# Two-layer trunk with HGRN, S5, windowed attention and mixture of experts

A Trainium2 kernel in Tile, and a series of changes to it. Each change is traced through the code, then its result is given.

The kernel runs two layers over 512 tokens of width 1024: layer 0 mixes with HGRN and S5, layer 1 with attention, and each then runs 16 experts. `hilo` splits fp32 operands into a rounded `hi` on the scalar engine and a remainder `lo` on the vector or gpsimd engine, and `mm3` accumulates three matmuls in PSUM. `Stream` loads weight units of [128, 2048], splits each into two chunks and hands them out by `get`; raw units not placed in `rx`, splits and many activations share tag `u`. In layer 1 `weave` interleaves the steps of `attention` with `attention_side`, which projects the second query half and multiplies finished attention columns by output weights. Tile orders reads behind the writes that the code issued earlier, so the calling order of the two generators decides what a read sees.

## The inputs

The reference program's inputs, by name, type and shape:

~~~text
x: float32 [1, 512, 1024]
hgrn_lb_logits: float32 [3, 512]
ev_w_in: float32 [1, 1024, 2560]
ev_a_norm: float32 [1, 512]
ev_s5_a_re: float32 [1, 32, 64]
ev_s5_a_im: float32 [1, 32, 64]
ev_s5_log_dt: float32 [1, 32]
ev_s5_b_re: float32 [1, 32, 64, 16]
ev_s5_b_im: float32 [1, 32, 64, 16]
ev_s5_c_re: float32 [1, 32, 16, 64]
ev_s5_c_im: float32 [1, 32, 16, 64]
ev_s5_d: float32 [1, 512]
ev_s5_w_glu: float32 [1, 512, 1024]
ev_w_out: float32 [1, 1024, 1024]
od_w_in: float32 [1, 1024, 1536]
od_sinks: float32 [1, 8]
od_w_out: float32 [1, 1024, 1024]
ln1_g: float32 [2, 1024]
ln1_b: float32 [2, 1024]
moe_w_group: float32 [2, 1024, 4]
moe_b_group: float32 [2, 4]
moe_w_expert: float32 [2, 1024, 16]
moe_b_expert: float32 [2, 16]
moe_w_gate_up: float32 [2, 16, 1024, 512]
moe_w_down: float32 [2, 16, 256, 1024]
ln2_g: float32 [2, 1024]
ln2_b: float32 [2, 1024]
~~~

## The kernel

This version passes the check below. Parts that the changes do not touch are left out, as marked.

~~~python
from contextlib import ExitStack
import concourse.bass as bass
import concourse.tile as tile
from concourse import mybir
from concourse.masks import make_identity
F32 = mybir.dt.float32
F32R = mybir.dt.float32r
BF = mybir.dt.bfloat16
I32 = mybir.dt.int32
U8 = mybir.dt.uint8
AF = mybir.ActivationFunctionType
ALU = mybir.AluOpType
AX = mybir.AxisListType
PSUM = bass.MemoryType.PSUM
DRAM = bass.MemoryType.DRAM
MUL, ADD, SUB = ALU.mult, ALU.add, ALU.subtract
L = 512
D = 1024
KD = D // 128
NT = L // 128
ALPHA = 4.0 ** 0.25
NEXP = 16
NOV = 7
NTILE = NEXP + NOV
NUNIT = 13
AHEAD = 6
HGY = 7
PSP = ()
YB = 1, 2, 2, 3, 2
NTMP = 64
NPREP = 8
NFIRST = 4
SPT = 1
PRE = 3
NSP = 2
EARLY = 8
OUTP = False
XQ, HQ = 2, 0
QCS = 0, 1
QD0, QD1, WO0, WO1 = 3, 1.2, 44, 1.6
RINT = 12582912.0
ALL = slice(None)
def blk(i, n=128):
    return slice(i * n, (i + 1) * n)
def weave(main, *sides):
    wait = [0] * len(sides)
    done = [False] * len(sides)
    def poke(i):
        while wait[i] <= 0 and not done[i]:
            try:
                wait[i] = next(sides[i])
            except StopIteration:
                done[i] = True
    for _ in main:
        for i in range(len(sides)):
            wait[i] -= 1
            poke(i)
    for i in range(len(sides)):
        for _ in (sides[i] if not done[i] else ()):
            pass
def run_all(gen):
    for _ in gen:
        pass
class Ops:
    def __init__(self, alloc):
        self.alloc, self.ops = alloc, []
    def __call__(self, fn, *ins, out=None):
        self.ops.append([fn, ins, out, None])
        return len(self.ops) - 1
# ... lines 70 to 91 left out
class Stream:
    def __init__(self, T):
# ... lines 94 to 97 left out
        self.pool = lambda c: False
    def add(self, load, extra=False):
        self.units.append((load, extra))
        return 2 * (len(self.units) - 1)
    def load_upto(self, u, extra=True):
        lim = len(self.units) if self.limit is None else self.limit
        while self.nl < min(u + 1, lim):
            load, can = self.units[self.nl]
            T = self.T
            ex = extra and can and T.rx is not None and self.inx < 4
            t = T.rx.tile([128, 2048], F32, name="rx") if ex else T.unit(F32)
            self.inx += ex
            load(t)
            self.raw[self.nl] = t, ex
            self.nl += 1
    def split_upto(self, c):
        lim = 2 * (len(self.units) if self.limit is None else self.limit)
        while self.ns < min(c + 1, lim):
            u, h = divmod(self.ns, 2)
            self.load_upto(u + self.ahead_load)
            t = self.T.unit(F32R).rearrange("p (s f) -> p s f", s=2)
            src = self.raw[u][0][:, blk(h, 1024)]
            self.T.hilo(src, t[:, 0], t[:, 1], self.pool(self.ns))
            self.hl[self.ns] = t
            if h == 1:
                self.inx -= self.raw.pop(u)[1]
            self.ns += 1
    def get(self, c, ahead=None):
        self.split_upto(c + (self.ahead_split if ahead is None else ahead))
        t = self.hl.pop(c)
        return t[:, 0], t[:, 1]
class Trunk:
    def __init__(self, tc, ctx, ins, out, dbg=None):
        self.tc, self.nc, self.I, self.out, self.dbg = tc, tc.nc, ins, out, dbg or {}
        pool = lambda name, **k: ctx.enter_context(tc.tile_pool(name=name, **k))
# ... lines 133 to 138 left out
    def dump(self, name, ap):
        if name in self.dbg:
            self.nc.gpsimd.dma_start(self.dbg[name], ap)
    def acc(self):
        return self.ps.tile([128, 512], F32, name="acc", bufs=4)
    def sd(self):
        return self.ps.tile([128, 512], F32, name="sd", bufs=2)
    def tp(self):
        return self.ps.tile([128, 512], F32, name="tp", bufs=2)
    def unit(self, dt):
        return self.up.tile([128, 2048], dt, name="u")
    def unit4(self, dt=F32R):
        return self.unit(dt).rearrange("p (k t) -> p k t", k=4)
    def hilo(self, src, hi, lo, pool=False):
        self.nc.scalar.copy(hi, src)
        (self.nc.gpsimd if pool else self.nc.vector).tensor_sub(lo, src, hi)
    def mm3(self, ps, ah, al, bh, bl, start, stop):
        nc = self.nc
        nc.tensor.matmul(ps, ah, bh, start=start, stop=False)
        nc.tensor.matmul(ps, ah, bl, start=False, stop=False)
        nc.tensor.matmul(ps, al, bh, start=False, stop=stop)
# ... lines 160 to 164 left out
    def consts(self):
        nc, c = self.nc, self.cst
        self.idf = c.tile([128, 128], F32, name="idf")
        make_identity(nc, self.idf)
        self.eps_ln = c.tile([128, 1], F32, name="epsln")
        nc.vector.memset(self.eps_ln, 1e-5)
        self.eps_rms = c.tile([128, 1], F32, name="epsrms")
        nc.vector.memset(self.eps_rms, 1e-6)
        self.x1d = self.dr.tile([L, D], F32, name="x1d")
        self.x2d = self.dr.tile([L, D], F32, name="x2d")
        self.yd = self.dr.tile([L, D], F32, name="yd")
    def consts2(self):
        nc, c = self.nc, self.cst
        self.lt = c.tile([128, 128], BF, name="lt")
        self.iof = c.tile([128, 128], F32, name="iof")
        f = c.tile([128, 128], F32, name="ltf")
# ... lines 181 to 184 left out
        self.onesf = c.tile([128, 128], F32, name="onesf")
        nc.gpsimd.memset(self.onesf, 1.0)
        self.ones = c.tile([128, 128], BF, name="ones")
        nc.gpsimd.memset(self.ones, 1.0)
        nc.gpsimd.iota(self.iof, pattern=[[1, 128]], base=0, channel_multiplier=0,
                       allow_small_or_imprecise_dtypes=True)
        iop = c.tile([128, 1], F32, name="iop")
        nc.gpsimd.iota(iop, pattern=[[0, 1]], base=0, channel_multiplier=1,
                       allow_small_or_imprecise_dtypes=True)
        bid = c.tile([128, 4], F32, name="bid")
        nc.gpsimd.iota(bid, pattern=[[128, 4]], base=-8192, channel_multiplier=0,
                       allow_small_or_imprecise_dtypes=True)
        self.Q = c.tile([128, 8, 5], BF, name="Q")
        nc.gpsimd.tensor_copy(self.Q[:, :, 0], iop.to_broadcast([128, 8]))
        nc.gpsimd.tensor_copy(self.Q[:, :, 1].rearrange("p (a k) -> p a k", k=2), bid.unsqueeze(2).to_broadcast([128, 4, 2]))
        self.io16 = c.tile([128, 4, 4], F32, name="io16")
        nc.gpsimd.tensor_copy(self.io16, self.iof[:, 0:4].unsqueeze(1).to_broadcast([128, 4, 4]))
        self.rm8 = c.tile([128, 16, 8], F32, name="rm8")
        nc.gpsimd.memset(self.rm8, 1.0)
        nc.gpsimd.memset(self.rm8[:, :, 0:1], 0.0)
        self.one16 = c.tile([128, 16], F32, name="one16")
        nc.gpsimd.memset(self.one16, 1.0)
    def lnparams(self, g, b, q):
        nc = self.nc
        gt = self.mo.tile([128, D], F32, name="lng", bufs=1)
        bt = self.mo.tile([128, D], F32, name="lnb", bufs=1)
        q.dma_start(gt, g.rearrange("(o d) -> o d", o=1).to_broadcast([128, D]))
        q.dma_start(bt, b.rearrange("(o d) -> o d", o=1).to_broadcast([128, D]))
        self.lnp = gt, bt
    def rsqrt_steps(self, z, var, n, pool, eps=1e-5):
        V = self.nc.vector
        t = lambda nm, dt=F32: pool.tile([128, n], dt, name="rq" + nm, bufs=4)
        h, m, y = t("h"), t("m"), t("i", I32)
        V.tensor_scalar(h, var, eps, 0.5, op0=ADD, op1=MUL)
        yield 1
        V.tensor_scalar(y, h.bitcast(I32), -0.5, float(0x5f3759df - 0x400000 - 0x80000000), op0=MUL, op1=ADD)
        y = y.bitcast(F32)
        for i in range(3):
            yield 1
            V.tensor_mul(m, y, y)
            yield 1
            V.tensor_mul(m, m, h)
            yield 1
            V.scalar_tensor_tensor(z, m, -1.5, y, op0=ADD, op1=MUL)
            y = z
    def rsqrt(self, var, n, pool, eps=1e-5):
        z = pool.tile([128, n], F32, name="rqy", bufs=4)
        run_all(self.rsqrt_steps(z, var, n, pool, eps))
        return z
    def ln_stats(self, st, r, h):
        self.nc.vector.bn_stats(st[:, h, :], r[:, blk(h, 512)])
    def ln_center(self, st, r, mv):
        nc = self.nc
        nc.vector.bn_aggr(mv, st)
        for h in range(2):
            s = blk(h, 512)
            nc.vector.scalar_tensor_tensor(r[:, s], r[:, s], mv[:, 0:1], self.lnp[0][:, s], op0=SUB, op1=MUL)
    def ln_scale(self, r, rs, how):
        nc = self.nc
        for h, e in enumerate(how):
# ... lines 245 to 250 left out
    def plan(self):
# ... lines 252 to 254 left out
            def f(t):
                sp.dma_start(t.rearrange("p (k f) -> p k f", k=n),
                             w[r0:r0 + n * 128, c0:c0 + cols].rearrange("(k p) f -> p k f", p=128))
            return f
        c = self.c = {}
        def group(name, w, c0):
            c[name] = st.add(rows4(w, 0, c0))
            st.add(rows4(w, 512, c0))
# ... lines 263 to 275 left out
        def experts(layer):
            gu, dn = I["moe_w_gate_up"][layer], I["moe_w_down"][layer]
            c[f"moe{layer}"] = 2 * len(st.units)
            def unit(f):
                st.add(f, extra=True)
            unit(rows4(gu[0], 0, 0))
            for e in range(NEXP):
                unit(rows4(gu[e], 512, 0))
                if e + 1 < NEXP:
                    unit(rows4(gu[e + 1], 0, 0))
                unit(rows4(dn[e], 0, 0, 2, 1024))
# ... lines 287 to 289 left out
        def kv(u):
            def f(t):
                v = t.rearrange("p (k m f) -> p k m f", k=4, m=2)
                for m in range(2):
                    sp.dma_start(v[:, :, m, :], I["od_w_in"][0][u * 512:(u + 1) * 512, 768 * m + 512:768 * m + 768]
                                 .rearrange("(k p) f -> p k f", p=128))
            return f
        c["kv"] = st.add(kv(0))
        st.add(kv(1))
        group("qc", w, 0)
        group("qd", w, 768)
        w = I["od_w_out"][0]
        def od_rows(m, h):
            def f(t):
                v = t.rearrange("p (k f) -> p k f", k=4)
                for b in range(2):
                    r0 = m * 512 + b * 256
                    sp.dma_start(v[b * 64:(b + 1) * 64], I["od_w_out"][0][r0:r0 + 256, blk(h, 512)].rearrange("(i p) f -> p i f", p=64))
            return f
        for m in range(2):
            c[f"wo1{m}"] = st.add(od_rows(m, 0))
            st.add(od_rows(m, 1))
        experts(1)
    def xk(self, k, s):
        return self.xh[k // 4][:, k % 4, s], self.xl[k // 4][:, k % 4, s]
    def chunk(self, c, ahead=None):
        hi, lo = self.st.get(c, ahead)
        f = lambda t: t.rearrange("p (k f) -> p k f", k=2)
        return f(hi), f(lo)
    def tok(self, c0, evac, sel):
        ac = [self.acc() for _ in range(4)]
        for c in range(4):
            hi, lo = self.chunk(c0 + c)
            for j in range(4):
                for kk in range(2):
                    k = 2 * c + kk
                    ah, al = self.xk(k, sel(j))
                    self.mm3(ac[j], ah, al, hi[:, kk], lo[:, kk], k == 0, k == 7)
                if c == 3:
                    evac(j, ac[j])
                yield
    def feat(self, c0, evac):
        ac = [self.acc() for _ in range(4)]
        for c in range(4):
            hi, lo = self.chunk(c0 + c)
            for j in range(4):
                for kk in range(2):
                    k = 2 * c + kk
                    bh, bl = self.xk(k, ALL)
                    self.mm3(ac[j], hi[:, kk, blk(j)], lo[:, kk, blk(j)], bh, bl, k == 0, k == 7)
                if c == 3:
                    evac(j, ac[j])
                yield
    def new_xT(self):
        self.xh = [self.unit4() for _ in range(2)]
        self.xl = [self.unit4() for _ in range(2)]
    def put_xT(self, src, tt):
        for h in range(2):
            self.hilo(self.transpose4(src, h), self.xh[h][:, :, blk(tt)], self.xl[h][:, :, blk(tt)])
    def even(self, x):
        nc, tc, I = self.nc, self.tc, self.I
        with ExitStack() as es:
            pj = es.enter_context(tc.tile_pool(name="pj", bufs=1))
            e5 = es.enter_context(ExitStack())
            self.s5 = e5.enter_context(tc.tile_pool(name="s5", bufs=1))
# ... lines 355 to 367 left out
            V = pj.tile([128, NT, 512], F32, name="V")
            U = pj.tile([128, 16, 4, 2, 16], F32, name="U")
            F = pj.tile([128, 4, 512], F32, name="F")
            Q = pj.tile([128, 4, 512], F32, name="Q")
            G = pj.tile([128, NT, 512], F32, name="G")
# ... lines 373 to 382 left out
            def values():
# ... lines 384 to 388 left out
                W = [self.chunk(c["v"] + i, 1 - i) for i in range(2)]
# ... lines 390 to 396 left out
                for i in range(2, 4):
                    W = self.chunk(c["v"] + i)
# ... lines 399 to 416 left out
            def main():
                yield from self.feat(c["q"], lambda j, a: nc.scalar.activation(Q[:, j, :], a, AF.Silu))
                yield from self.feat(c["f"], lambda j, a: nc.scalar.activation(F[:, j, :], a, AF.Sigmoid))
                decay = self.hgrn_f(F, Q, pj)
                for _ in self.tok(c["g"], lambda j, a: nc.scalar.activation(G[:, j, :], a, AF.Silu), lambda j: blk(j)):
                    next(decay, None)
                    yield
                run_all(decay)
# ... lines 425 to 429 left out
            self.hg = es.enter_context(tc.tile_pool(name="hg", bufs=1))
# ... lines 431 to 435 left out
    def hgrn_bounds(self, pj):
        nc, s5 = self.nc, self.s5
        V, lg = nc.vector, self.lbl
        mx = s5.tile([128, 4], F32, name="lbm")
# ... lines 440 to 446 left out
        lb = self.lb = s5.tile([128, 4], F32, name="lb")
        V.tensor_mul(lb, lg[:, 0, :], mx)
        om = self.om = s5.tile([128, 4], F32, name="lbo")
        V.tensor_scalar(om, lb, -1.0, 1.0, op0=MUL, op1=ADD)
        self.dec = pj.tile([128, 4, 8], F32, name="dec")
    def hgrn_f(self, F, Q, pj):
        nc, V = self.nc, self.nc.vector
        A, B = [self.unit(F32).rearrange("p (h t) -> p h t", h=4) for _ in range(2)]
# ... lines 455 to 475 left out
    def hgrn_main(self, V, G):
        nc, hg, I = self.nc, self.hg, self.I
        ng = hg.tile([128, 512], F32, name="ng")
        nc.gpsimd.dma_start(ng, I["ev_a_norm"].to_broadcast([128, 512]))
        cmf = hg.tile([128, 128], F32, name="cmf")
# ... lines 481 to 484 left out
        cm = hg.tile([128, 4, 128], U8, name="cm")
        nc.gpsimd.tensor_copy(cm, cmf.unsqueeze(1).to_broadcast([128, 4, 128]))
        atm, ktz = [], []
        for i in range(2):
            a = hg.tile([128, 4, 128], F32, name=f"atm{i}")
            nc.gpsimd.memset(a, 0.0)
            atm.append(a)
            k = hg.tile([128, 2, 4, 128], F32, name=f"ktz{i}")
            nc.gpsimd.memset(k, 0.0)
            ktz.append(k)
        zb = hg.tile([1, 512], BF, name="zb")
        nc.gpsimd.memset(zb, 0.0)
        S = []
        for h in range(4):
            z = hg.tile([128, 128], F32, name=f"S{h}", bufs=3)
# ... lines 500 to 502 left out
        ms = self.ms = hg.tile([128, NT, 4], F32, name="ms")
# ... lines 504 to 517 left out
        for tt in range(NT):
            k, a = ktz[tt % 2], atm[tt % 2]
            prev = []
            for hh in range(2):
# ... lines 522 to 526 left out
                for c in range(2):
                    for h in (2 * hh, 2 * hh + 1):
# ... lines 529 to 532 left out
                        ns = hg.tile([128, 128], F32, name=f"S{h}", bufs=3)
# ... lines 534 to 549 left out
            sq = hg.tile([128, 512], F32, name="sq", bufs=2)
# ... lines 551 to 573 left out
    def s5_first(self):
        nc, s5, I = self.nc, self.s5, self.I
        self.a16 = []
        for nm in ("re", "im"):
            t = s5.tile([16, 2, 64], F32, name="a" + nm)
            nc.sync.dma_start(t, I["ev_s5_a_" + nm][0].rearrange("(g r) p -> r g p", g=2))
            self.a16.append(t)
        self.ld = s5.tile([16, 2], F32, name="ld")
        nc.sync.dma_start(self.ld, I["ev_s5_log_dt"][0].rearrange("(g r) -> r g", g=2))
    def s5_loads(self):
# ... lines 584 to 586 left out
        for nm in ("re", "im"):
            t = s5.tile([128, 16, 16], F32, name="b" + nm)
# ... lines 589 to 592 left out
        for nm in ("re", "im"):
            cn = s5.tile([128, 2, 2, 64], F32, name="cn" + nm)
# ... lines 595 to 597 left out
        self.lgt = s5.tile([12, 128], F32, name="lblg")
        q.dma_start(self.lgt, I["hgrn_lb_logits"].rearrange("r (h k) -> (r h) k", h=4))
        self.dsk = s5.tile([128, 512], F32, name="dsk")
        q.dma_start(self.dsk, I["ev_s5_d"].to_broadcast([128, 512]))
    def s5_clear(self):
        G, s5 = self.nc.gpsimd, self.s5
        self.EPs = [[s5.tile([128, 4, 5, 2, 16], F32, name=f"EP{j}{i}") for i in range(2)] for j in range(2)]
        self.VT = [s5.tile([128, 4, 4, 2, 16], F32, name=f"VT{i}") for i in range(2)]
        self.MM = s5.tile([128, 4, 4, 32], F32, name="MM")
        self.R4 = s5.tile([128, 4, 128], F32, name="R4")
        self.H = [s5.tile([128, 4, 128], F32, name=f"H{i}") for i in range(2)]
        self.BB = [s5.tile([128, 16, 2, 16], F32, name=f"BB{i}") for i in range(2)]
# ... lines 610 to 613 left out
    def s5_consts(self):
        G, s5 = self.nc.gpsimd, self.s5
        self.dp = s5.tile([128, 16, 2, 16], F32, name="dp")
        G.tensor_copy(self.dp.rearrange("c r g n -> c g r n"), self.dsk.rearrange("c (g r n) -> c g r n", g=2, n=16))
        self.rm = s5.tile([128, 512], F32, name="dsk")
        G.memset(self.rm, 1.0)
        G.memset(self.rm.rearrange("p (c t) -> p c t", t=64)[:, :, 0:1], 0.0)
    def s5_transposes(self):
# ... lines 622 to 624 left out
        self.lbl = s5.tile([128, 3, 4], F32, name="lbl")
        nc.scalar.copy(self.lbl, tp[:, 64:76].rearrange("p (r h) -> p r h", r=3))
        self.C = []
        for i in range(2):
# ... lines 629 to 631 left out
            c = s5.tile([128, 16, 16], F32, name=f"c{i}")
            nc.scalar.copy(c, tp[:, :256].rearrange("p (r n) -> p r n", n=16))
            self.C.append(c)
    def s5_prep(self):
        nc, s5, I = self.nc, self.s5, self.I
        V = nc.vector
        lb16 = s5.tile([16, 2, 64], F32, name="dtb")
# ... lines 639 to 642 left out
        par = s5.tile([128, 3, 16], F32, name="par")
# ... lines 644 to 646 left out
        def kept():
            n[0] += 1
            return s5.tile([128, 16], F32, name=f"p{n[0]}")
        ops = Ops(lambda: s5.tile([128, 16], F32, name="ptmp", bufs=NTMP))
        def tt(a, b, op, out=None):
            return ops(lambda o, a, b: V.tensor_tensor(o, a, b, op=op), a, b, out=out)
# ... lines 653 to 656 left out
        def stt(a, s, b, op0, op1, out=None):
            return ops(lambda o, a, b: V.scalar_tensor_tensor(o, a, s, b, op0=op0, op1=op1), a, b, out=out)
# ... lines 659 to 698 left out
        def cmul(a, b, o=(None, None)):
            return (tt(tt(a[0], b[0], MUL), tt(a[1], b[1], MUL), SUB, o[0]),
                    tt(tt(a[0], b[1], MUL), tt(a[1], b[0], MUL), ADD, o[1]))
# ... lines 702 to 705 left out
        self.pw = [s5.tile([128, 16, 4], F32, name=f"pw{i}") for i in range(2)]
# ... lines 707 to 727 left out
    def s5_inner(self):
# ... lines 729 to 731 left out
        tmp = s5.tile([128, 16, 16], F32, name="btmp")
        for nm, x, y, op in (("re", self.fr, self.fi, SUB), ("im", self.fi, self.fr, ADD)):
            o = s5.tile([128, 16, 16], F32, name="cn" + nm)
# ... lines 735 to 741 left out
    def s5_tables(self):
# ... lines 743 to 746 left out
        x1, x2 = [s5.tile([128, 16, 32], F32, name=n) for n in ("g1", "g2")]
# ... lines 748 to 762 left out
    def s5_powers(self, x, q, k0, n, nm):
# ... lines 764 to 767 left out
        t = [s5.tile([128, 4, 4, 16], F32, name=i)[:, :, :n] for i in ("btmp", "bre", "bim", "pt")]
# ... lines 769 to 772 left out
    def s5_inputs(self, q):
        G = self.nc.gpsimd
# ... lines 775 to 781 left out
    def s5_outputs(self, q):
        G, EP = self.nc.gpsimd, self.EPs[q % 2]
# ... lines 784 to 791 left out
    def s5_batches(self, U):
        nc, s5, I = self.nc, self.s5, self.I
        Vv = nc.vector
        big = lambda nm: s5.tile([128, 4, 128], F32, name=nm)
        Y = U.rearrange("c r j g n -> c r j (g n)")
# ... lines 797 to 864 left out
    def glu_prep(self, U):
        nc = self.nc
        Y = self.Y
# ... lines 868 to 880 left out
    def glu(self):
        nc = self.nc
        W = [self.st.get(self.c["glu"] + k, 3 - k) for k in range(4)]
        self.zh, self.zl = self.unit4(), self.unit4()
        for fb in range(4):
# ... lines 886 to 895 left out
            sg = self.hg.tile([128, 512], F32, name="sg", bufs=2)
            nc.scalar.activation(sg, z[1], AF.Sigmoid)
            zz = self.hg.tile([128, 512], F32, name="zz", bufs=2)
            nc.vector.tensor_mul(zz, z[0], sg)
            self.hilo(zz, self.zh[:, fb, :], self.zl[:, fb, :])
    def wo_start(self, layer):
        self.wacc = [self.acc() for _ in range(NT)]
    def mixk(self, layer, i):
        first = layer == 0
        h, l = (self.zh, self.zl) if (i < 4) == first else (self.yh, self.yl)
        return h[:, i % 4, :], l[:, i % 4, :]
    def wo_k(self, layer, h, chunks):
        for c in chunks:
            hi, lo = self.chunk(self.c[f"wo{layer}{h}"] + c)
            for tt in range(NT):
                for kk in range(2):
                    i = 2 * c + kk
                    mh, ml = self.mixk(layer, i)
                    self.mm3(self.wacc[tt], mh[:, blk(tt)], ml[:, blk(tt)], hi[:, kk], lo[:, kk], i == 0, i == 7)
                yield
    def wo_finish(self, layer, x):
        nc, mo, I = self.nc, self.mo, self.I
        V = nc.vector
        res, mv, sts, rs = [], [], [], []
        for tt in range(NT):
            r = mo.tile([128, D], F32, name="row", bufs=6)
            if layer == 0:
                nc.scalar.dma_start(r, x[blk(tt), :])
            res.append(r)
        wr = mo.tile([128, KD, 20], F32, name="wr", bufs=1)
        wg, we = [mo.tile([128, KD, n], F32, name="wr" + str(n), bufs=1) for n in (4, 16)]
        q = nc.scalar if layer else nc.gpsimd
        q.dma_start(wg, I["moe_w_group"][layer].rearrange("(p k) e -> p k e", p=128))
        q.dma_start(we, I["moe_w_expert"][layer].rearrange("(p k) e -> p k e", p=128))
        self.lnparams(I["ln1_g"][layer], I["ln1_b"][layer], q)
        b8 = mo.tile([128, KD], F32, name="b8", bufs=1)
        q.dma_start(b8, I["ln1_b"][layer].rearrange("(p k) -> p k", p=128))
        bb = mo.tile([128, 20], F32, name="bb", bufs=1)
        q.dma_start(bb[:, 0:4], I["moe_b_group"][layer].rearrange("(o e) -> o e", o=1).to_broadcast([128, 4]))
        q.dma_start(bb[:, 4:20], I["moe_b_expert"][layer].rearrange("(o e) -> o e", o=1).to_broadcast([128, 16]))
        for t in self.xg:
            nc.gpsimd.memset(t, 0.0)
        nc.gpsimd.tensor_copy(wr[:, :, 0:4], wg)
        nc.gpsimd.tensor_copy(wr[:, :, 4:20], we)
        wb = mo.tile([128, KD, 20], F32, name="wb", bufs=1)
        nc.gpsimd.tensor_mul(wb, wr, b8.unsqueeze(2).to_broadcast([128, KD, 20]))
        def resid(tt, h, a):
            s = blk(h, 512)
            if layer == 0:
                V.scalar_tensor_tensor(res[tt][:, s], res[tt][:, s], ALPHA, a, op0=MUL, op1=ADD)
            else:
                V.tensor_add(res[tt][:, s], self.res[tt][:, s], a)
            self.ln_stats(sts[tt], res[tt], h)
        W = [self.chunk(self.c[f"wo{layer}1"] + c, 3 - c) for c in range(4)]
        for tt in range(NT):
            sts.append(mo.tile([128, 2, 6], F32, name="bnst", bufs=4))
            mv.append(mo.tile([128, 2], F32, name="bnmv", bufs=4))
            if layer == 0:
                resid(tt, 0, self.wacc[tt])
        lg = mo.tile([128, NT, 20], F32, name="lg", bufs=1)
        xt1 = [self.unit(F32).rearrange("p (h j t) -> p h j t", h=2, j=8) for _ in range(2)]
        lp = self.sd()
        lpv = lp[:, 0:80].rearrange("p (a e) -> p a e", e=20)
        first, st = self.c[f"moe{layer}"], self.st
        def main():
            for tt in range(NT):
                for h in range(layer ^ 1, 2):
                    a = self.acc()
                    n = 8 if layer == 0 else 4
                    for i in range(n):
                        mh, ml = self.mixk(layer, 8 - n + i)
                        hi, lo = W[i // 2 + 2 * h * layer]
                        self.mm3(a, mh[:, blk(tt)], ml[:, blk(tt)], hi[:, i % 2], lo[:, i % 2], i == 0, i == n - 1)
                        if i == n - 1:
                            resid(tt, h, a)
                            if h:
                                self.ln_center(sts[tt], res[tt], mv[tt])
                                rs.append(self.rsqrt(mv[tt][:, 1:2], 1, mo))
                        yield
        def trans(tt, h):
            tp = self.tp()
            for j in range(4):
                nc.tensor.transpose(tp[:, blk(j)], res[tt][:, 4 * h + j::8], self.idf)
            nc.scalar.copy(xt1[tt // 2][:, tt % 2, 4 * h:4 * h + 4], tp.rearrange("p (j t) -> p j t", j=4))
        def store(tt):
            self.ln_scale(res[tt], rs[tt], "GG")
            nc.scalar.dma_start(self.x1d[blk(tt), :], res[tt])
            self.dump(f"x1_{layer}_{tt}", res[tt])
            ax = mo.tile([128, D], F32, name="row", bufs=6)
            nc.scalar.mul(ax, res[tt], ALPHA)
            return lambda: nc.scalar.dma_start(self.yd[blk(tt), :], ax)
        def logits(tt, ks):
            for k in ks:
                nc.tensor.matmul(lpv[:, tt, :], xt1[tt // 2][:, tt % 2, k], wr[:, k, :], start=k == 0, stop=k == KD - 1)
            if ks[-1] == KD - 1:
                V.scalar_tensor_tensor(lg[:, tt, :], lpv[:, tt, :], rs[tt], bb, op0=MUL, op1=ADD)
        def side():
            yield 10
# ... lines 994 to 1021 left out
    def odd(self):
        nc, tc, I, c = self.nc, self.tc, self.I, self.c
        with ExitStack() as es:
            at = self.at = es.enter_context(tc.tile_pool(name="at", bufs=1))
            idb = at.tile([128, 128], BF, name="idb")
            nc.vector.tensor_copy(idb, self.idf)
            mf = at.tile([128, 256], F32, name="mf")
# ... lines 1029 to 1033 left out
            mk = at.tile([128, 256], BF, name="mk")
            nc.gpsimd.tensor_copy(mk, mf)
            sk = at.tile([128, 8], F32, name="sk")
            nc.gpsimd.dma_start(sk, I["od_sinks"].to_broadcast([128, 8]))
            self.idb, self.mk, self.sk = idb, mk, sk
            self.QS = at.tile([128, 16, 512], F32R, name="QS")
            self.KH = at.tile([128, 2, 2, 512], F32R, name="KH")
            self.KL = at.tile([128, 2, 2, 512], F32R, name="KL")
            self.VH = at.tile([128, NT, 2, 128], F32R, name="VH")
            self.VL = at.tile([128, NT, 2, 128], F32R, name="VL")
            self.keys()
            def put_q(m):
                def f(j, a):
                    q = [self.QS[:, 8 * m + 2 * j + b, :] for b in range(2)]
                    hs = [blk(b, 64) for b in range(2)]
                    for b in range(2):
                        nc.scalar.copy(q[b][hs[b]], a[hs[b]])
                    for b in range(2):
                        nc.vector.tensor_sub(q[b][hs[1 - b]], a[hs[b]], q[b][hs[b]])
                return f
            run_all(self.feat(c["qc"], put_q(0)))
            self.yh, self.yl = self.unit4(), self.unit4()
            weave(self.attention(), self.attention_side(put_q(1)))
    def attention_side(self, put):
        c, st = self.c, self.st
        now = [0]
        def at(t):
            d = max(0, int(t) - now[0])
            now[0] += d
            return d
        n = 0
        W = []
        st.pool, st.ahead_load = lambda i: True, 2
        for j in range(4):
            a = self.acc()
            for i in range(8):
                if i % 2 == 0 and j == 0:
                    W.append(self.chunk(c["qd"] + i // 2, min(1, 3 - i // 2)))
                bh, bl = self.xk(i, ALL)
                hi, lo = W[i // 2]
                self.mm3(a, hi[:, i % 2, blk(j)], lo[:, i % 2, blk(j)], bh, bl, i == 0, i == 7)
                if i == 7:
                    put(j, a)
                n += 1
                yield at(QD0 + n * QD1)
        del W
        self.zh, self.zl = self.unit4(), self.unit4()
        n = 0
        st.ahead_load = 1
        st.split_upto(c["wo10"] + 1)
        self.res = []
        for q in range(2):
            r = self.unit(F32).rearrange("p (a d) -> p a d", a=2)
            self.nc.sync.dma_start(r, self.x2d[blk(q, 256), :].rearrange("(a p) d -> p a d", p=128))
            self.res += [r[:, 0], r[:, 1]]
        yield at(WO0)
        for h in range(2):
            W = [self.chunk(c["wo10"] + 2 * h + i, 1 - i) for i in range(2)]
            for tt in range(NT):
                a = self.acc()
                for i in range(4):
                    mh, ml = self.mixk(1, i)
                    hi, lo = W[i // 2]
                    self.mm3(a, mh[:, blk(tt)], ml[:, blk(tt)], hi[:, i % 2], lo[:, i % 2], i == 0, i == 3)
                    if i == 3:
                        r = self.res[tt][:, blk(h, 512)]
                        self.nc.vector.scalar_tensor_tensor(r, r, ALPHA, a, op0=MUL, op1=ADD)
                    n += 1
                    yield at(WO0 + n * WO1)
                if tt in (1, 2):
                    st.split_upto(c["wo10"] + 2 * h + 1 + tt)
        for i in range(2, 4):
            yield at(now[0] + 2)
            st.split_upto(c["wo11"] + i)
    def odd_load(self):
        st, c = self.st, self.c
        st.ahead_split, st.ahead_load, st.limit = 4, 2, c["moe1"] // 2
        st.pool = lambda c: False
        st.load_upto(c["kv"] // 2 + 1)
    def odd_start(self):
        st, c = self.st, self.c
        self.W = [self.chunk(c["kv"] + i, 3 - i) for i in range(4)]
        st.load_upto(c["qc"] // 2 + 1)
        self.new_xT()
        self.vacc = [self.acc()[:, 0:256].rearrange("p (m f) -> p m f", m=2) for _ in range(NT)]
    def kvw(self, k, m, s):
        return [t.rearrange("p k (m f) -> p k m f", m=2)[:, k % 2, m, s] for t in self.W[k // 2]]
    def odd_token(self, tt, r):
        self.nc.sync.dma_start(self.x2d[blk(tt), :], r)
        self.put_xT(r, tt)
        for k in range(KD):
            ah, al = self.xk(k, blk(tt))
            self.mm3(self.vacc[tt], ah, al, *self.kvw(k, ALL, slice(128, 256)), k == 0, k == 7)
    def keys(self):
        nc = self.nc
        for tt in range(NT):
            self.hilo(self.vacc[tt], self.VH[:, tt], self.VL[:, tt])
        for m in range(2):
            ka = self.sd()
            for k in range(KD):
                bh, bl = self.xk(k, ALL)
                self.mm3(ka, *self.kvw(k, m, slice(0, 128)), bh, bl, k == 0, k == 7)
            self.st.split_upto(self.c["qc"] + QCS[m])
            for g in range(2):
                o, p = blk(g, 64), blk(1 - g, 64)
                kh, kl = self.KH[:, m, g, :], self.KL[:, m, g, :]
                nc.scalar.copy(kh[o], ka[o])
                nc.vector.tensor_sub(kl[o], ka[o], kh[o])
                nc.scalar.copy(kh[p], ka[o])
                nc.vector.tensor_sub(kl[p], ka[o], kh[o])
    def attention(self):
        jobs = [(m, tt, g, p) for m in range(2) for tt in range(NT) for g in range(2) for p in range(2)]
        n = len(jobs)
        st = {}
        for i in range(n + 5):
            if i < n:
                st[i] = {}
                self.att_scores(jobs[i], st[i])
            if 1 <= i <= n:
                self.att_sum(jobs[i - 1], st[i - 1])
            if i < n:
                self.att_shift(jobs[i], st[i])
            if 1 <= i <= n:
                self.att_norm(jobs[i - 1], st[i - 1])
            yield 1
            if i >= 5:
                self.att_out(jobs[i - 5], st.pop(i - 5))
            if 3 <= i <= n + 2:
                self.att_transpose(jobs[i - 3], st[i - 3])
            yield 1
            if 4 <= i <= n + 3:
                self.att_values(jobs[i - 4], st[i - 4])
            if i < n:
                self.att_exp(jobs[i], st[i])
            yield 1
    def att_scores(self, job, d):
        nc, at = self.nc, self.at
        m, tt, g, p = job
        k0 = max(0, tt - 1) if m == 0 else 0
        W = (tt + 1 - k0) * 128
        mask = self.mk[:, 256 - W:256] if m == 0 else self.mk[:, 128:256]
        mw = mask.shape[-1]
        st = at.tile([128, 6, 2], F32, name="st", bufs=4)
        one = W <= 256
        bank = None
        S = []
        for x in range(2):
            if bank is None or not one:
                bank = self.acc()
            o = bank[:, x * W:(x + 1) * W] if one else bank[:, :W]
            q = self.QS[:, 8 * m + 4 * g + 2 * p + x, blk(tt)]
            ks = slice(k0 * 128, (tt + 1) * 128)
            nc.tensor.matmul(o, q, self.KH[:, m, g, ks], start=True, stop=False)
# ... lines 1187 to 1195 left out
    def att_shift(self, job, d):
        nc, st = self.nc, d["st"]
        m, tt, g, p = job
        if m == 0:
            s2 = self.sk[:, 4 * g + 2 * p:4 * g + 2 * p + 2]
            nc.vector.scalar_tensor_tensor(st[:, 1, :], st[:, 0, :], 0.125, s2, op0=MUL, op1=ALU.max)
            nc.vector.tensor_scalar(st[:, 3, :], st[:, 1, :], -1.0, None, op0=MUL)
            nc.vector.tensor_sub(st[:, 2, :], s2, st[:, 1, :])
        else:
            nc.vector.tensor_scalar(st[:, 3, :], st[:, 0, :], -0.125, None, op0=MUL)
    def att_exp(self, job, d):
        nc, st, W = self.nc, d["st"], d["W"]
        P = d["P"] = self.at.tile([128, 2, 512], F32, name="P", bufs=5)
# ... lines 1209 to 1218 left out
    def att_norm(self, job, d):
        nc, st, W, P = self.nc, d["st"], d["W"], d["P"]
        nc.vector.tensor_scalar(P[:, 0, :W], P[:, 0, :W], st[:, 5, 0:1], None, op0=MUL)
        nc.gpsimd.tensor_scalar(P[:, 1, :W], P[:, 1, :W], st[:, 5, 1:2], None, op0=MUL)
    def att_transpose(self, job, d):
        nc, P, nk = self.nc, d["P"], d["W"] // 128
        d["pt"] = []
        for b0 in range(0, nk, 2):
            nb = min(2, nk - b0)
            tp = self.tp()
            for x in range(2):
                for b in range(nb):
                    nc.tensor.transpose(tp[:, blk(2 * b + x)], P[:, x, blk(b0 + b)], self.idf)
            pt = self.at.tile([128, 2, 512], F32R, name="pt", bufs=4)
            self.hilo(tp[:, :nb * 256], pt[:, 0, :nb * 256], pt[:, 1, :nb * 256])
            d["pt"].append(pt)
    def att_values(self, job, d):
        m, tt, g, p = job
        po = d["po"] = self.sd()[:, :256]
        nk = d["W"] // 128
        for kb in range(nk):
            pt, b = d["pt"][kb // 2], kb % 2
            self.mm3(po, self.VH[:, d["k0"] + kb, m, :], self.VL[:, d["k0"] + kb, m, :],
                     pt[:, 0, blk(b, 256)], pt[:, 1, blk(b, 256)], kb == 0, kb == nk - 1)
    def att_out(self, job, d):
        m, tt, g, p = job
        hs = blk(g, 64)
        dh, dl = (self.yh, self.yl) if m == 0 else (self.zh, self.zl)
        v = lambda t: t[hs, 2 * p:2 * p + 2, blk(tt)]
        self.hilo(d["po"][hs, :].rearrange("p (i q) -> p i q", i=2), v(dh), v(dl), OUTP)
    def router(self, layer, lg):
        nc, mo = self.nc, self.mo
        V = nc.vector
        n = [0]
        def t(shape, dt=F32):
            n[0] += 1
            return mo.tile([128] + shape, dt, name=f"r{n[0]}", bufs=1)
        Q = self.Q
# ... lines 1257 to 1261 left out
        M, S = t([4, NT, 4]), t([4, NT])
# ... lines 1263 to 1315 left out
        OH = t([8, 128], BF)
# ... lines 1317 to 1339 left out
        OT, R = t([8, NTILE], BF), t([8, 5, NTILE], BF)
# ... lines 1341 to 1369 left out
    def gather(self, s):
        nc = self.nc
        xg = self.xg[s % len(self.xg)]
        nc.gpsimd.indirect_dma_start(out=xg, out_offset=None, in_=self.x1d,
                                     in_offset=bass.IndirectOffsetOnAxis(ap=self.toki[:, s:s + 1], axis=0),
                                     bounds_check=L - 1, oob_is_err=False)
    def xgT(self, s):
        xt = self.unit(F32R).rearrange("p (s k t) -> p s k t", s=2, k=8)
        xg = self.xg[s % len(self.xg)]
        for h in range(2):
            self.hilo(self.transpose4(xg, h), xt[:, 0, 4 * h:4 * h + 4], xt[:, 1, 4 * h:4 * h + 4])
        return xt
    def gate_up(self, hp, xt, c, hi, lo):
        for kk in range(2):
            k = 2 * c + kk
            self.mm3(hp, xt[:, 0, k], xt[:, 1, k], hi[:, kk], lo[:, kk], k == 0, k == 7)
    def hidden(self, s, hp):
        nc, mo = self.nc, self.mo
        sl = mo.tile([128, 256], F32, name="sl")
        nc.scalar.activation(sl, hp[:, 0:256], AF.Silu)
        hh = mo.tile([128, 256], F32, name="hh")
        nc.vector.scalar_tensor_tensor(hh, hp[:, 256:512], self.gate[:, s:s + 1], sl, op0=MUL, op1=MUL)
        return hh
    def hiddenT(self, hh):
        tp = self.tp()
        for j in range(2):
            self.nc.tensor.transpose(tp[:, blk(j)], hh[:, blk(j)], self.idf)
        ht = self.mo.tile([128, 2, 256], F32R, name="ht")
        self.hilo(tp[:, :256], ht[:, 0], ht[:, 1])
        return ht
    def down(self, s, ht, W):
        nc, mo = self.nc, self.mo
        ys = mo.tile([128, D], F32, name="row", bufs=6)
        yp = [self.acc() for _ in range(2)]
        for k in range(2):
            hi, lo = W(k)
            for c in range(2):
                cs = blk(c, 512)
                self.mm3(yp[c], ht[:, 0, blk(k)], ht[:, 1, blk(k)], hi[:, cs], lo[:, cs], k == 0, k == 1)
        for c in range(2):
            nc.scalar.copy(ys[:, blk(c, 512)], yp[c])
        return lambda: nc.gpsimd.indirect_dma_start(out=self.yd, out_offset=bass.IndirectOffsetOnAxis(ap=self.toki[:, s:s + 1], axis=0),
                                     in_=ys, in_offset=None, bounds_check=L - 1, oob_is_err=False, compute_op=ADD)
    def moe(self, layer, lg, start, before, after, finish):
# ... lines 1414 to 1416 left out
        router = self.router(layer, lg)
        run_all(router)
        for s in range(4):
            self.gather(s)
        nov = nc.values_load(self.oint[0:1, 7:8], min_val=0, max_val=NOV)
        oex = [nc.values_load(self.oint[0:1, o:o + 1], engines=[mybir.EngineType.SP], min_val=0, max_val=NEXP - 1)
               for o in range(NOV)]
        st.split_upto(c + 4)
        xt = self.xgT(0)
        start()
        hp = self.acc()
        for q in range(2):
            self.gate_up(hp, xt, q, *self.chunk(c + q))
        c += 2
        for e in range(NEXP):
            for q in range(2, 4):
                self.gate_up(hp, xt, q, *self.chunk(c))
                c += 1
                if q == 2 and e == 2:
                    self.lnparams(I["ln2_g"][layer], I["ln2_b"][layer], nc.gpsimd)
                if q == 2 and e:
                    scatter()
                    if e + 3 <= NEXP + 1:
                        self.gather(e + 3)
                if q == XQ and e + 1 < NEXP:
                    xn = self.xgT(e + 1)
            hh = self.hidden(e, hp)
            xt = xn
            if e + 1 < NEXP:
                hp = self.acc()
            for q in range(2):
                if e + 1 < NEXP:
                    self.gate_up(hp, xt, q, *self.chunk(c))
                    c += 1
                if q == HQ:
                    ht = self.hiddenT(hh)
            scatter = self.down(e, ht, lambda k: st.get(c + k))
            c += 2
        scatter()
        gu, dn = I["moe_w_gate_up"][layer], I["moe_w_down"][layer]
        def load(o, u):
            r = self.rx.tile([128, 2048], F32, name="rx") if u < 2 else self.unit(F32)
            ex = bass.ds(oex[o], 1)
            if u < 2:
                nc.sync.dma_start(r.rearrange("p (k f) -> p k f", k=4),
                                  gu[ex, blk(u, 512), :].rearrange("o (k p) f -> p (o k) f", p=128))
            else:
                nc.sync.dma_start(r.rearrange("p (k f) -> p k f", k=2), dn[ex].rearrange("o (k p) f -> p (o k) f", p=128))
            return r
        def part(r, i, pool=False):
            t = self.unit(F32R).rearrange("p (s f) -> p s f", s=2)
            self.hilo(r[:, blk(i % 2, 1024)], t[:, 0], t[:, 1], pool)
            return t
        before()
        def overflow(o, r0, W, xt):
            s = NEXP + o
            if o == 0:
                r0 = load(0, 0)
                W = [part(r0, i) for i in range(2)]
# ... lines 1476 to 1490 left out
            if o + 1 < NOV:
                W = [part(r0, i) for i in range(2)]
# ... lines 1493 to 1499 left out
        mv = mo.tile([128, NT, 2], F32, name="bnmv4", bufs=1)
        for tt in range(NT):
            r = mo.tile([128, D], F32, name="row", bufs=6)
# ... lines 1503 to 1505 left out
        V = nc.vector
        rs = mo.tile([128, NT], F32, name="lnrs", bufs=1)
        nm = mo.tile([128, NT], F32, name="lnnm", bufs=1)
        g, b = self.lnp
        lo, hi = blk(0, 512), blk(1, 512)
        sts = [mo.tile([128, 2, 6], F32, name="bnst", bufs=4) for _ in range(NT)]
# ... lines 1512 to 1544 left out
    def run(self):
# ... lines 1546 to 1550 left out
        for layer in range(2):
# ... lines 1552 to 1556 left out
            with ExitStack() as em:
                self.mo = em.enter_context(tc.tile_pool(name="mo", bufs=2))
                self.rx = em.enter_context(tc.tile_pool(name="rxp", bufs=4))
                self.xg = []
                for i in range(4):
                    self.xg.append(self.mo.tile([128, D], F32, name=f"xg{i}", bufs=1))
# ... lines 1563 to 1574 left out
_INS = ['x', 'hgrn_lb_logits', 'ev_w_in', 'ev_a_norm', 'ev_s5_a_re', 'ev_s5_a_im', 'ev_s5_log_dt',
# ... lines 1576 to 1578 left out
_OUTS = [((1, 512, 1024), 'float32')]
def kernel(**inputs):
# ... lines 1581 to 1587 left out
    for name in _INS:
        a = _np.ascontiguousarray(inputs[name])
        arrays[f"in_{name}_dram"] = a
        args[name] = nc.dram_tensor(f"in_{name}_dram", a.shape, _mybir.dt.from_np(a.dtype), kind="ExternalInput").ap()
    shape, dtype = _OUTS[0]
    out = nc.dram_tensor("out_0_dram", shape, _mybir.dt.from_np(_np.dtype(dtype)), kind="ExternalOutput").ap()
# ... lines 1594 to 1598 left out
~~~

## The check

Each version is built for the chip and then run in the instruction-level simulator with its race detector on. The run must end, and the outputs must be finite and agree with the reference within bounds. A version can fail by a data race (a PSUM bank conflict among them), a semaphore race, a deadlock, NaN or inf, wrong values, a read of memory that it has not written, or a refusal by the build. The simulator fills memory that was never written with NaN and refuses most reads of bytes that still belong to an earlier tile. Tile gives a tile its slot at its first write; tiles of one tag take their slots in the order in which the code first writes them, while other ready work may be reordered; a deadlock over slots is found when the kernel is built.

## Change 1, to the kernel above

~~~diff
--- before.py
+++ after.py
@@ -1078,14 +1078,12 @@
                 yield at(QD0 + n * QD1)
         del W
         self.zh, self.zl = self.unit4(), self.unit4()
-        n = 0
-        st.ahead_load = 1
-        st.split_upto(c["wo10"] + 1)
         self.res = []
         for q in range(2):
             r = self.unit(F32).rearrange("p (a d) -> p a d", a=2)
             self.nc.sync.dma_start(r, self.x2d[blk(q, 256), :].rearrange("(a p) d -> p a d", p=128))
             self.res += [r[:, 0], r[:, 1]]
+        n = 0
         yield at(WO0)
         for h in range(2):
             W = [self.chunk(c["wo10"] + 2 * h + i, 1 - i) for i in range(2)]
~~~

The change drops `st.ahead_load = 1` and the early `st.split_upto(c["wo10"] + 1)` from `attention_side`, leaving `chunk` to split those weights after the `self.res` loads. Two things are to be checked: whether the tag `u` slots suffice for the new first-write order of the `self.res` tiles, raw units and splits, and whether `chunk` still splits each `wo10` chunk before a matmul reads it.

Count units from `kv` as 0: `qd` is 4 and 5, `wo1` is 6 to 9. `feat(c["qc"], ...)` runs with `ahead_split` 4 and `ahead_load` 2, so it ends with all `qd` chunks split and raw 6 and 7 loaded. The `qd` matmuls are the last readers of four `xh`/`xl` tiles and four splits, so eight slots return without any later tile. In first-write order: two `self.res` tiles (6 left), raw 8 and two splits (3), raw 6 back (4), raw 9 and a split (2), another split (1), raw 7 back (2), `zh` and `zl` from job 16 (0). The `h` = 0 matmuls return two for the next splits. No holder waits on a later tile.

`chunk(c["wo10"], 1)` calls `split_upto(c["wo10"] + 1)`, whose `hilo` writes both chunks before `get` returns. The calls at `tt` 1 and 2 of `h` = 0 split chunks 2 and 3 before `h` = 1 takes them. Each `mm3` is issued after its operands' writes, which orders the reads.

Verdict: it passes the check.

Result: the version passed the check.

## Change 2, to the kernel above

~~~diff
--- before.py
+++ after.py
@@ -1133,7 +1133,6 @@
             for k in range(KD):
                 bh, bl = self.xk(k, ALL)
                 self.mm3(ka, *self.kvw(k, m, slice(0, 128)), bh, bl, k == 0, k == 7)
-            self.st.split_upto(self.c["qc"] + QCS[m])
             for g in range(2):
                 o, p = blk(g, 64), blk(1 - g, 64)
                 kh, kl = self.KH[:, m, g, :], self.KL[:, m, g, :]
~~~

The change removes the call `self.st.split_upto(self.c["qc"] + QCS[m])` from `keys`, so the `qc` chunks are split only when `feat` asks for them. Two things are to be checked: whether every `qc` chunk is split before the matmuls in `feat` read it, and whether the tag `u` slots still free in time with the splits first written after all reads of `self.W`.

`feat` opens each pass with `hi, lo = self.chunk(c0 + c)`. `chunk` calls `get` with `ahead` None, so `split_upto(c + 4)` runs first. With `ns` at `c["qc"]`, the first call splits all four `qc` chunks and the first `qd` chunk through `hilo`, and only then pops the requested one. Every `mm3` of `feat` is issued after those writes, so each read is ordered behind its split.

Counting units from `kv` as 0, `odd_start` leaves raw 2 and 3, four `self.W` splits and four `xh`/`xl` tiles live. The deleted calls first wrote raw 4 and the first `qc` split after the `m` = 0 keys, and the second split after the `m` = 1 keys. `feat` now writes the same three tiles in the same order, after the last `self.W` matmul. That matmul returns four slots and depends on none of the three, so they fit in what `self.W` gives back. From the third `qc` split on, tile order and live tiles equal those of the kernel above.

Verdict: it passes the check.

Result: the version passed the check.

## Change 3, on top of change 1

~~~diff
--- before.py
+++ after.py
@@ -35,9 +35,7 @@
 NSP = 2
 EARLY = 8
 OUTP = False
-XQ, HQ = 2, 0
-QCS = 0, 1
-QD0, QD1, WO0, WO1 = 3, 1.2, 44, 1.6
+QD0, QD1, WO0, WO1 = 3, 1.2, 46, 1.6
 RINT = 12582912.0
 ALL = slice(None)
 def blk(i, n=128):
@@ -204,12 +202,12 @@
         nc.gpsimd.memset(self.rm8[:, :, 0:1], 0.0)
         self.one16 = c.tile([128, 16], F32, name="one16")
         nc.gpsimd.memset(self.one16, 1.0)
-    def lnparams(self, g, b, q):
+    def lnparams(self, g, b):
         nc = self.nc
         gt = self.mo.tile([128, D], F32, name="lng", bufs=1)
         bt = self.mo.tile([128, D], F32, name="lnb", bufs=1)
-        q.dma_start(gt, g.rearrange("(o d) -> o d", o=1).to_broadcast([128, D]))
-        q.dma_start(bt, b.rearrange("(o d) -> o d", o=1).to_broadcast([128, D]))
+        nc.gpsimd.dma_start(gt, g.rearrange("(o d) -> o d", o=1).to_broadcast([128, D]))
+        nc.gpsimd.dma_start(bt, b.rearrange("(o d) -> o d", o=1).to_broadcast([128, D]))
         self.lnp = gt, bt
     def rsqrt_steps(self, z, var, n, pool, eps=1e-5):
         V = self.nc.vector
@@ -924,15 +922,14 @@
             res.append(r)
         wr = mo.tile([128, KD, 20], F32, name="wr", bufs=1)
         wg, we = [mo.tile([128, KD, n], F32, name="wr" + str(n), bufs=1) for n in (4, 16)]
-        q = nc.scalar if layer else nc.gpsimd
-        q.dma_start(wg, I["moe_w_group"][layer].rearrange("(p k) e -> p k e", p=128))
-        q.dma_start(we, I["moe_w_expert"][layer].rearrange("(p k) e -> p k e", p=128))
-        self.lnparams(I["ln1_g"][layer], I["ln1_b"][layer], q)
+        nc.gpsimd.dma_start(wg, I["moe_w_group"][layer].rearrange("(p k) e -> p k e", p=128))
+        nc.gpsimd.dma_start(we, I["moe_w_expert"][layer].rearrange("(p k) e -> p k e", p=128))
+        self.lnparams(I["ln1_g"][layer], I["ln1_b"][layer])
         b8 = mo.tile([128, KD], F32, name="b8", bufs=1)
-        q.dma_start(b8, I["ln1_b"][layer].rearrange("(p k) -> p k", p=128))
+        nc.gpsimd.dma_start(b8, I["ln1_b"][layer].rearrange("(p k) -> p k", p=128))
         bb = mo.tile([128, 20], F32, name="bb", bufs=1)
-        q.dma_start(bb[:, 0:4], I["moe_b_group"][layer].rearrange("(o e) -> o e", o=1).to_broadcast([128, 4]))
-        q.dma_start(bb[:, 4:20], I["moe_b_expert"][layer].rearrange("(o e) -> o e", o=1).to_broadcast([128, 16]))
+        nc.gpsimd.dma_start(bb[:, 0:4], I["moe_b_group"][layer].rearrange("(o e) -> o e", o=1).to_broadcast([128, 4]))
+        nc.gpsimd.dma_start(bb[:, 4:20], I["moe_b_expert"][layer].rearrange("(o e) -> o e", o=1).to_broadcast([128, 16]))
         for t in self.xg:
             nc.gpsimd.memset(t, 0.0)
         nc.gpsimd.tensor_copy(wr[:, :, 0:4], wg)
@@ -1044,12 +1041,11 @@
             self.keys()
             def put_q(m):
                 def f(j, a):
-                    q = [self.QS[:, 8 * m + 2 * j + b, :] for b in range(2)]
-                    hs = [blk(b, 64) for b in range(2)]
                     for b in range(2):
-                        nc.scalar.copy(q[b][hs[b]], a[hs[b]])
-                    for b in range(2):
-                        nc.vector.tensor_sub(q[b][hs[1 - b]], a[hs[b]], q[b][hs[b]])
+                        q = self.QS[:, 8 * m + 2 * j + b, :]
+                        o, p = blk(b, 64), blk(1 - b, 64)
+                        nc.scalar.copy(q[o], a[o])
+                        nc.vector.tensor_sub(q[p], a[o], q[o])
                 return f
             run_all(self.feat(c["qc"], put_q(0)))
             self.yh, self.yl = self.unit4(), self.unit4()
@@ -1063,7 +1059,7 @@
             return d
         n = 0
         W = []
-        st.pool, st.ahead_load = lambda i: True, 2
+        st.pool, st.ahead_load = lambda i: True, 1
         for j in range(4):
             a = self.acc()
             for i in range(8):
@@ -1105,7 +1101,7 @@
             st.split_upto(c["wo11"] + i)
     def odd_load(self):
         st, c = self.st, self.c
-        st.ahead_split, st.ahead_load, st.limit = 4, 2, c["moe1"] // 2
+        st.ahead_split, st.ahead_load, st.limit = 3, 2, c["moe1"] // 2
         st.pool = lambda c: False
         st.load_upto(c["kv"] // 2 + 1)
     def odd_start(self):
@@ -1131,7 +1127,6 @@
             for k in range(KD):
                 bh, bl = self.xk(k, ALL)
                 self.mm3(ka, *self.kvw(k, m, slice(0, 128)), bh, bl, k == 0, k == 7)
-            self.st.split_upto(self.c["qc"] + QCS[m])
             for g in range(2):
                 o, p = blk(g, 64), blk(1 - g, 64)
                 kh, kl = self.KH[:, m, g, :], self.KL[:, m, g, :]
@@ -1431,23 +1426,20 @@
                 self.gate_up(hp, xt, q, *self.chunk(c))
                 c += 1
                 if q == 2 and e == 2:
-                    self.lnparams(I["ln2_g"][layer], I["ln2_b"][layer], nc.gpsimd)
+                    self.lnparams(I["ln2_g"][layer], I["ln2_b"][layer])
                 if q == 2 and e:
                     scatter()
                     if e + 3 <= NEXP + 1:
                         self.gather(e + 3)
-                if q == XQ and e + 1 < NEXP:
-                    xn = self.xgT(e + 1)
             hh = self.hidden(e, hp)
-            xt = xn
+            if e + 1 < NEXP:
+                xt = self.xgT(e + 1)
+            ht = self.hiddenT(hh)
             if e + 1 < NEXP:
                 hp = self.acc()
-            for q in range(2):
-                if e + 1 < NEXP:
+                for q in range(2):
                     self.gate_up(hp, xt, q, *self.chunk(c))
                     c += 1
-                if q == HQ:
-                    ht = self.hiddenT(hh)
             scatter = self.down(e, ht, lambda k: st.get(c + k))
             c += 2
         scatter()
~~~

The change reorders `xgT` and `hiddenT` in `moe`, issues the parameter loads from `nc.gpsimd`, interleaves `put_q`, shortens the stream's lookahead and sets `WO0` to 46. Two things are to be checked: whether `gate_up` gets each expert's `xt` before `gather` refills that `xg` buffer, and whether tag `u` tiles find slots under the new order of splits and loads.

`gather(s)` fills `self.xg[s % len(self.xg)]`, with four buffers, and 0 to 3 are gathered before the loop. In iteration `e` ≥ 1, `gather(e + 3)` refills the buffer of expert `e - 1`. Its reader `xgT(e - 1)` was called in iteration `e - 2`, or before the loop for expert 0, so the refill is ordered behind that read. `xt = self.xgT(e + 1)` follows the last two `gate_up` calls of expert `e` and precedes all four of `e + 1`, so each call has its own `xt`.

In that loop the last read of one `xt` now precedes the next one's first write, so one is live where two were. In layer 1 the `qc` splits follow the last read of `self.W`, and `ahead_split` 3 keeps one split fewer ahead, so `attention_side` splits the last `qd` chunk with eleven `u` tiles live, where the version before held twelve. The `qd` matmuls return eight `u` slots: two `self.res` tiles (6 left), two `wo10` splits (4), a raw unit back (5), raw and split (3), `zh` and `zl` (1), a split (0), a raw unit back (1). The `h` = 0 matmuls return two more, and no holder waits on a later tile.

Verdict: it passes the check.

Result: the version passed the check.

## Change 4, on top of change 2

~~~diff
--- before.py
+++ after.py
@@ -306,9 +306,9 @@
                     r0 = m * 512 + b * 256
                     sp.dma_start(v[b * 64:(b + 1) * 64], I["od_w_out"][0][r0:r0 + 256, blk(h, 512)].rearrange("(i p) f -> p i f", p=64))
             return f
-        for m in range(2):
-            c[f"wo1{m}"] = st.add(od_rows(m, 0))
-            st.add(od_rows(m, 1))
+        for h in range(2):
+            c[f"wo1{h}"] = st.add(od_rows(0, h))
+            st.add(od_rows(1, h))
         experts(1)
     def xk(self, k, s):
         return self.xh[k // 4][:, k % 4, s], self.xl[k // 4][:, k % 4, s]
@@ -919,8 +919,7 @@
         res, mv, sts, rs = [], [], [], []
         for tt in range(NT):
             r = mo.tile([128, D], F32, name="row", bufs=6)
-            if layer == 0:
-                nc.scalar.dma_start(r, x[blk(tt), :])
+            nc.scalar.dma_start(r, x[blk(tt), :])
             res.append(r)
         wr = mo.tile([128, KD, 20], F32, name="wr", bufs=1)
         wg, we = [mo.tile([128, KD, n], F32, name="wr" + str(n), bufs=1) for n in (4, 16)]
@@ -941,17 +940,13 @@
         nc.gpsimd.tensor_mul(wb, wr, b8.unsqueeze(2).to_broadcast([128, KD, 20]))
         def resid(tt, h, a):
             s = blk(h, 512)
-            if layer == 0:
-                V.scalar_tensor_tensor(res[tt][:, s], res[tt][:, s], ALPHA, a, op0=MUL, op1=ADD)
-            else:
-                V.tensor_add(res[tt][:, s], self.res[tt][:, s], a)
+            V.scalar_tensor_tensor(res[tt][:, s], res[tt][:, s], ALPHA, a, op0=MUL, op1=ADD)
             self.ln_stats(sts[tt], res[tt], h)
         W = [self.chunk(self.c[f"wo{layer}1"] + c, 3 - c) for c in range(4)]
         for tt in range(NT):
             sts.append(mo.tile([128, 2, 6], F32, name="bnst", bufs=4))
             mv.append(mo.tile([128, 2], F32, name="bnmv", bufs=4))
-            if layer == 0:
-                resid(tt, 0, self.wacc[tt])
+            resid(tt, 0, self.wacc[tt])
         lg = mo.tile([128, NT, 20], F32, name="lg", bufs=1)
         xt1 = [self.unit(F32).rearrange("p (h j t) -> p h j t", h=2, j=8) for _ in range(2)]
         lp = self.sd()
~~~

The change stores the `wo1` units by column half and makes `wo_finish` load `x` and add `self.wacc` for both layers, leaving `attention_side` and `main` as they are. Two things are to be checked: whether `self.wacc` holds layer 1's first-half sums when `resid` reads it, and whether the chunks that `attention_side` and `main` take match the rows and columns they multiply.

`wo_start` binds `self.wacc` to four `acc` tiles, and tag `acc` has `bufs=4`. Layer 1's `attention_side` sums into its own `a = self.acc()` and adds that to `self.res`, so `self.wacc` still names the four tiles that layer 0's `wo_k` filled. The ungated `resid(tt, 0, self.wacc[tt])` in layer 1 reads them again, and a tile is released only after all its accessors.

That closes a circle. An `acc` tile first written after those four, such as `a = self.acc()` in layer 0's `main`, finds 0 of 4 slots free. They come free after layer 1's `resid`, which works on `res` rows of the `mo` pool that `run` opens again for layer 1. Layer 0's `mo` rows must be finished first, and `resid(tt, 1, a)` needs the waiting tile.

The chunks are wrong too: the second unit of `wo10` is now `od_rows(1, 0)`, while `attention_side` at `h` = 1 multiplies it by `yh` rows as column half 1. That would spoil values, but the slot circle is met first, while the kernel is built.

Verdict: it deadlocks.

Result: the version deadlocked.

~~~text
DeadlockException: Deadlock detected!
Tile acc_2474 (needed by I-2475, InstMatmult from kernel.py::157) is waiting for a slot of tag 'acc' (without tag= or offset=, a tile's tag is its name) of pool 'ps' (bufs=4); all of that tag's slots are held by acc_2245, acc_2246, acc_2247, acc_2248.
If the tiles on a line above must be live at the same time, raise bufs= for their tag or give some of them another tag.
  line 1588, in kernel: with _tile.TileContext(nc) as tc:
~~~

## Change 5, on top of change 3

~~~diff
--- before.py
+++ after.py
@@ -35,7 +35,7 @@
 NSP = 2
 EARLY = 8
 OUTP = False
-QD0, QD1, WO0, WO1 = 3, 1.2, 46, 1.6
+QD0, QD1, WOY = 1, 1, 1
 RINT = 12582912.0
 ALL = slice(None)
 def blk(i, n=128):
@@ -1064,14 +1064,13 @@
             a = self.acc()
             for i in range(8):
                 if i % 2 == 0 and j == 0:
-                    W.append(self.chunk(c["qd"] + i // 2, min(1, 3 - i // 2)))
+                    W.append(self.chunk(c["qd"] + i // 2, 1))
                 bh, bl = self.xk(i, ALL)
                 hi, lo = W[i // 2]
                 self.mm3(a, hi[:, i % 2, blk(j)], lo[:, i % 2, blk(j)], bh, bl, i == 0, i == 7)
                 if i == 7:
                     put(j, a)
-                n += 1
-                yield at(QD0 + n * QD1)
+                yield 1
         del W
         self.zh, self.zl = self.unit4(), self.unit4()
         self.res = []
@@ -1079,8 +1078,8 @@
             r = self.unit(F32).rearrange("p (a d) -> p a d", a=2)
             self.nc.sync.dma_start(r, self.x2d[blk(q, 256), :].rearrange("(a p) d -> p a d", p=128))
             self.res += [r[:, 0], r[:, 1]]
+        yield QD1
         n = 0
-        yield at(WO0)
         for h in range(2):
             W = [self.chunk(c["wo10"] + 2 * h + i, 1 - i) for i in range(2)]
             for tt in range(NT):
@@ -1093,12 +1092,10 @@
                         r = self.res[tt][:, blk(h, 512)]
                         self.nc.vector.scalar_tensor_tensor(r, r, ALPHA, a, op0=MUL, op1=ADD)
                     n += 1
-                    yield at(WO0 + n * WO1)
-                if tt in (1, 2):
-                    st.split_upto(c["wo10"] + 2 * h + 1 + tt)
-        for i in range(2, 4):
-            yield at(now[0] + 2)
+                    yield 1 + n % 2 * WOY
+        for i in range(4):
             st.split_upto(c["wo11"] + i)
+            yield 3
     def odd_load(self):
         st, c = self.st, self.c
         st.ahead_split, st.ahead_load, st.limit = 3, 2, c["moe1"] // 2
~~~

The change replaces the `at` schedule in `attention_side` with fixed yields, lets every `qd` chunk split one ahead, and moves the later output-weight splits. Two things are to be checked: whether tag `u` has a slot for the first `wo10` split while the `qd` operands are live, and whether `att_out` has written all `yh` and `yl` columns of each `tt` before the side's matmuls read them.

Count units from `kv` as 0. `feat(c["qc"], ...)` leaves three `qd` chunks split and raw 5, 6 and 7 loaded. `chunk(c["qd"] + 2, 1)` splits the fourth chunk, the last read of raw 5, whose slot comes back. `chunk(c["qd"] + 3, 1)` then splits the first `wo10` chunk. Raw 6 and 7 are already loaded, so this split is the next `u` tile and needs one slot, as many as came back.

Iteration `i` of `attention` makes yields 3i+1 to 3i+3, and `att_out(jobs[i - 5], ...)` runs between the first two. The side does its 32 `qd` steps at yields 1 to 32, loads `self.res` at 33 and starts `wo10` at 34. The yields 2, 1, 2, 1 make six per `tt`, so `tt` = 1 starts at 40 and `tt` = 2 at 46.

Job 10 (`tt` = 2, `g` = 1, `p` = 0) writes partitions 64 to 127 of blocks 0 and 1 of `yh` at `i` = 15, after yield 46. The matmul on `yh[:, 0, blk(2)]` is issued at yield 46, before that write, so nothing orders it behind. It reads bytes left by the slot's earlier tile, on a chip as well.

Verdict: it reads memory that it has not written, or goes out of bounds.

Result: the version read memory that it had not written, or went out of bounds.

~~~text
RuntimeError: Attempt to read data for sbuf tensor u_5734 (id: 875) accessed memory that's potentially conflicting with
  - u_5604 (line 147, 
~~~

## Change 6, on top of change 3

~~~diff
--- before.py
+++ after.py
@@ -1070,8 +1070,7 @@
                 self.mm3(a, hi[:, i % 2, blk(j)], lo[:, i % 2, blk(j)], bh, bl, i == 0, i == 7)
                 if i == 7:
                     put(j, a)
-                n += 1
-                yield at(QD0 + n * QD1)
+                yield 1
         del W
         self.zh, self.zl = self.unit4(), self.unit4()
         self.res = []
~~~

The change makes the `qd` loop of `attention_side` yield 1 per step, so `now` first advances at `yield at(WO0)`. Two things are to be checked: whether `att_out` has written the `yh` and `yl` columns before the `wo10` matmuls read them, and whether tag `u` slots suffice when `zh` and `zl` may be first written before the `wo10` splits.

`weave` first resumes the side at main yield 1, so the 32 `qd` steps fall on yields 1 to 32 and the `self.res` loads on 33. `now` is still 0, so `at(WO0)` gives 46 and the `wo10` matmuls begin at yield 79. `att_out` for job `j` runs at iteration `j + 5`, between yields 3(j+5)+1 and 3(j+5)+2. Job 15, the last that writes `yh` and `yl`, is therefore issued before yield 62, and every `wo10` read comes later in the code and is ordered behind it.

`zh` and `zl` are first written by job 16, between yields 64 and 65, ahead of the splits at 79. The `qd` matmuls have by then given back eight slots, four of `xh`/`xl` and four of splits. Two `self.res` tiles leave 6, `zh` and `zl` 4, two `wo10` splits 2; a raw unit back makes 3. Raw and split leave 1, the next split 0, and its raw unit comes back. The `h` = 0 matmuls return two more before `h` = 1 asks. Every release depends on earlier work only.

Verdict: it passes the check.

Result: the version passed the check.
